# A change to a kernel

A Trainium2 kernel in Tile. Each change is traced through the code before it is run; then its result is given, and at the end why.

## The inputs

From the reference program:

~~~python
D_MODEL = 1024
BATCH = 1
SEQ = 512
DEPTH = 2
GRID_W = 64
CTX_LEN = 256
HEAD_DIM = 64
BRANCH_W = 256
N_BRANCH = 4
A_Q_HEADS = 4
A_KV_HEADS = 2
D_Q_HEADS = 4
D_KV_HEADS = 2
FNET_GROUPS = 4
SGU_GROUPS = 4
GROUP_W = 64
CHUNK = 128
Q_BLOCK = 128
WINDOW = 128
ROPE_BASE = 10000.0
EPS = 1e-6
KV_W = 128
IN_SIZES = (BRANCH_W, KV_W, KV_W, BRANCH_W,
            BRANCH_W, KV_W, KV_W, BRANCH_W,
            BRANCH_W, BRANCH_W,
            BRANCH_W, BRANCH_W, BRANCH_W)
IN_W = 9 * BRANCH_W + 4 * KV_W
kernel_name = "hybrid_prefix_dit_block"
_drawn_inputs = setup_inputs
def setup_inputs(seed: int = 0) -> dict:
    key = jax.random.key(seed)
    ks = jax.random.split(key, 24)
    f32 = jnp.float32
    nrm = lambda k, shape, s: jax.random.normal(k, shape, f32) * s
    return {
        'x': nrm(ks[0], (BATCH, SEQ, D_MODEL), 1.0),
        'c': nrm(ks[1], (BATCH, D_MODEL), 1.0),
        'ctx': nrm(ks[2], (BATCH, CTX_LEN, D_MODEL), 1.0),
        'c_ctx': nrm(ks[3], (D_MODEL,), 1.0),
        'norm_w': 1.0 + nrm(ks[4], (DEPTH, D_MODEL), 0.02),
        'w_ada': nrm(ks[5], (DEPTH, D_MODEL, 3 * D_MODEL), 0.5 * D_MODEL ** -0.5),
        'b_ada': nrm(ks[6], (DEPTH, 3 * D_MODEL), 0.02),
        'w_in': nrm(ks[7], (DEPTH, D_MODEL, IN_W), D_MODEL ** -0.5),
        'qn_a': 1.0 + nrm(ks[8], (DEPTH, HEAD_DIM), 0.02),
        'kn_a': 1.0 + nrm(ks[9], (DEPTH, HEAD_DIM), 0.02),
        'qn_d': 1.0 + nrm(ks[10], (DEPTH, HEAD_DIM), 0.02),
        'kn_d': 1.0 + nrm(ks[11], (DEPTH, HEAD_DIM), 0.02),
        'sink_d': nrm(ks[12], (DEPTH, D_Q_HEADS), 0.5),
        'w_fnet': nrm(ks[13], (DEPTH, FNET_GROUPS, GROUP_W, GROUP_W), GROUP_W ** -0.5),
        'w_sp': nrm(ks[14], (DEPTH, SGU_GROUPS, CHUNK, CHUNK), CHUNK ** -0.5),
        'b_sp': 1.0 + nrm(ks[15], (DEPTH, SGU_GROUPS, CHUNK), 0.02),
        'w_br': nrm(ks[16], (DEPTH, N_BRANCH, BRANCH_W, D_MODEL), BRANCH_W ** -0.5),
        'w_merge': nrm(ks[17], (DEPTH, D_MODEL, N_BRANCH * D_MODEL), D_MODEL ** -0.5),
        'b_merge': nrm(ks[18], (DEPTH, N_BRANCH * D_MODEL), 0.02),
        'w_out': nrm(ks[19], (DEPTH, D_MODEL, D_MODEL), D_MODEL ** -0.5),
    }
def setup_inputs(seed=0):
    import zlib
    import numpy as np
    out = dict(_drawn_inputs(seed))
    spreads = {}
    factors = {'ctx': 5.779,
     'norm_w': 8.0,
     'b_ada': 3.632,
     'qn_a': 8.0,
     'kn_a': 8.0,
     'qn_d': 8.0,
     'kn_d': 8.0,
     'sink_d': 8.0,
     'b_sp': 8.0,
     'b_merge': 8.0}
    for name, (base, spread) in spreads.items():
        noise = np.random.default_rng([zlib.crc32(name.encode()), seed]).standard_normal(out[name].shape)
        drawn = base * np.exp(spread * noise) if base else spread * noise
        out[name] = jnp.asarray(drawn.astype(out[name].dtype))
    for name, factor in factors.items():
        out[name] = (out[name] * factor).astype(out[name].dtype)
    return out
~~~

## The kernel

This version passes the check below. Parts that the changes do not touch are left out, as marked.

~~~python
import numpy as np
import concourse.bass as bass
from concourse import mybir
dt = mybir.dt
F32 = dt.float32
F32R = dt.float32r
BF16 = dt.bfloat16
AF = mybir.ActivationFunctionType
ALU = mybir.AluOpType
AX = mybir.AxisListType
P = 128
D = 1024
KT = 8
NL = 512
# ... lines 15 to 24 stand in the diff
(B_K1, B_K2, B_QA1, B_QA2, B_V0, B_V1, B_QD1, B_QD2, B_AZ, B_DZ, B_CV0, B_CV1,
 B_CU, B_CZ, B_BF, B_BZ) = (0, 1, 2, 3, 4, 5, 6, 7, 8, 10, 12, 13, 14, 16, 18, 20)
NBLK = 22
R_A, R_D, R_B, R_C = 0, 1, 2, 3
S_BADA, S_NORM, S_BM, S_QK, S_SINK, S_N = 0, 24, 32, 64, 70, 74
C_ID, C_BONE, C_N = (0, 128, 256)
def hybrid_trunk(tc, xt, cv, crow, win, wst, wkv, wm, wo, wada, wadat, sm, bsp, wsp, wfn, kc, krope, kmask,
                 kdft, dfl, dfc, out):
    nc = tc.nc
    V = nc.vector
    A = nc.scalar
    G = nc.gpsimd
    T = nc.tensor
    from contextlib import ExitStack
    with ExitStack() as es:
        def pool(name, bufs, space=bass.MemoryType.SB):
            return es.enter_context(tc.tile_pool(name=name, bufs=bufs, space=space))
        pc = pool("const", 1)
        pools = {"h": pool("h", 16), "k": pool("k", 10), "m": pool("m", 2), "z": pool("z", 4),
                 "yb": pool("yb", 8), "sc": pool("sc", 3), "p": pool("p", 3)}
        pq = pool("q", 4)
        pw = pool("w", 3)
# ... lines 47 to 52 left out
        def tl(tag, name, dtype=F32):
            return pools[tag].tile([P, NT], dtype, name=name, tag=tag)
        def quad(name):
            return pools["m"].tile([P, 4, NT], F32, name=name, tag="m")
        def bank(name, tag="mm"):
            return psum[tag].tile([P, 512], F32, name=name, tag=tag)
# ... lines 59 to 61 left out
        def run(g):
            for _ in g:
                pass
# ... lines 65 to 67 left out
        for kk in range(KT):
# ... lines 69 to 71 left out
            xin.append(xq[:, kk % 4])
        k = pc.tile([P, C_N], F32, name="kconst")
        nc.sync.dma_start(k, kc)
        smts, mods = [], []
        for l in range(DEPTH):
            smts.append(pc.tile([P, S_N], F32, name=f"sm{l}"))
            mods.append(pc.tile([P, 24, 2], F32, name=f"mod{l}"))
        nc.sync.dma_start(smts[0], sm[0])
        ident = k[:, C_ID:C_ID + P]
        bone = k[:, C_BONE:C_BONE + P]
        cth = pc.tile([P, KT, 2], F32, name="cth")
        A.activation(cth, craw, AF.Tanh, scale=0.5)
        V.tensor_scalar(cth, cth, 0.5, 0.5, op0=ALU.mult, op1=ALU.add)
        cpad = tl("k", "cpad")[:, :KT * 32].rearrange("p (k c) -> p k c", c=32)
# ... lines 86 to 138 stand in the diff
                T.matmul(d, wh, xh[:, c0:c1], start=first and op, stop=False)
                T.matmul(d, wh, xl[:, c0:c1], start=False, stop=False)
            for d, c0, c1, op, cl in dsts:
                T.matmul(d, wl, xh[:, c0:c1], start=False, stop=last and cl)
        def mmp(dsts, wh, wl, xs, k0, total):
            for d, c0, c1, op, cl in dsts:
                for i, (xh, xl) in enumerate(xs):
                    q = slice(i * P, (i + 1) * P)
                    mm3([(d, c0, c1, op, cl)], wh[:, q], wl[:, q], xh, xl, k0 + i == 0, k0 + i == total - 1)
                    yield 1.27 * (c1 - c0)
        def split(full, cs, name, tag):
            hi, lo = tl(tag, name + "h", F32R), tl(tag, name + "l", F32R)
            A.copy(hi[:, cs], full[:, cs])
            G.tensor_sub(lo[:, cs], full[:, cs], hi[:, cs].bitcast(F32))
            return hi, lo
        def rsqrt(y, v, t, cs):
            A.activation(y[:, cs], v[:, cs], AF.Abs_reciprocal_sqrt)
            A.activation(t[:, cs], y[:, cs], AF.Square)
            V.scalar_tensor_tensor(out=t[:, cs], in0=t[:, cs], scalar=-0.5, in1=v[:, cs],
                                   op0=ALU.mult, op1=ALU.mult)
# ... lines 159 to 167 left out
        def ada_tile(j):
            acc = bank(f"ada{j}", "t")
            for k0 in (0, 4):
                w = pq.tile([P, 4, 256], F32, name=f"aw{j}_{k0}", tag="q")
                nc.sync.dma_start(w, wada[j, :, k0:k0 + 4])
                for i in range(4):
                    c = 32 * i
                    T.matmul(acc[c:c + 32, :256], cpad[:, k0 + i, :], w[:, i],
                             start=(k0 == 0), stop=(k0 == 4), tile_position=(0, c))
            yield
            asb = tl("sc", f"asb{j}")
            A.copy(asb[:, :256], acc[:, :256])
            tp = bank(f"atp{j}", "t")
            for i in range(2):
                T.transpose(tp[:, i * P:(i + 1) * P], asb[:, i * P:(i + 1) * P], ident)
            red = small(f"ared{j}", 4).rearrange("p (i v) -> p i v", v=2)
            V.tensor_reduce(out=red, in_=tp[:, :2 * P].rearrange("p (i g c) -> p i c g", g=4, c=32)[:, :, 0:2, :],
                            op=ALU.add, axis=AX.X)
            V.tensor_tensor(out=mods[0][:, j:j + 9:8, :], in0=red,
                            in1=smts[0][:, S_BADA + j:S_BADA + j + 9:8].unsqueeze(2).to_broadcast([P, 2, 2]),
                            op=ALU.add)
            mk_a(0, slice(j, j + 1))
            yield
        def ada_rest(names):
            cb = []
            for v in range(2):
                for half in range(2):
                    t = tl("z", f"cb{v}{half}")
                    nc.scalar.dma_start(t[:, :512], crow[v:v + 1, half * 512:half * 512 + 512].to_broadcast([P, 512]))
                    cb.append(t)
            yield 3000
            for v in range(2):
                for half in range(2):
                    t = cb[2 * v + half]
                    th = tl("sc", f"cbt{v}{half}")
                    A.activation(th[:, :512], t[:, :512], AF.Tanh, scale=0.5)
                    V.scalar_tensor_tensor(out=t[:, :512], in0=th[:, :512], scalar=1.0, in1=t[:, :512],
                                           op0=ALU.add, op1=ALU.mult)
                    yield 1000
            macc = {}
            for l, j in names:
                if l not in macc:
                    macc[l] = pc.tile([P, 24, 2, 2], F32, name=f"macc{l}", tag="macc")
# ... lines 211 to 217 stand in the diff
                            scalar=0.0, op0=ALU.mult, op1=ALU.add, accum_out=macc[l][:, j, v, half:half + 1])
# ... lines 219 to 227 stand in the diff
        class Norm:
            def __init__(self, l, name, cs, tag):
                self.l, self.name, self.cs, self.tag = l, name, cs, tag
            def tiles(self):
                if self.tag == "m":
                    q = quad(f"nq{self.name}")
                    return [q[:, i] for i in range(4)]
                return [tl(self.tag, f"nq{i}{self.name}") for i in range(4)]
            def square(self, kk, x, on_pe=False):
                cs = self.cs
                if on_pe:
                    if kk == 0:
                        self.tiles_()
                    s = tl("yb", f"sq{self.name}{kk}")
                    A.activation(s[:, cs], x[:, cs], AF.Square)
# ... lines 243 to 257 left out
            def tiles_(self):
                acc, self.v, self.t, self.r = self.tiles()
                c0, c1 = self.cs.start, self.cs.stop
# ... lines 261 to 270 left out
            def rstd(self):
# ... lines 272 to 277 left out
                for q in self.parts:
                    rsqrt(self.r, self.v, self.t, q)
            def apply(self, kk, x, hi, lo):
                cs = self.cs
                t = tl("sc", f"hx{self.name}{kk}")
                for v, q0, q1 in ((0, max(cs.start, NC), cs.stop), (1, max(cs.start, 0), min(cs.stop, NC))):
                    if q0 < q1:
                        q, sh = slice(q0, q1), mods[self.l][:, kk, v:v + 1]
                        V.scalar_tensor_tensor(out=t[:, q], in0=x[:, q], scalar=amuls[self.l][:, kk, v:v + 1],
                                               in1=self.r[:, q], op0=ALU.mult, op1=ALU.mult)
                        A.activation(hi[:, q], t[:, q], AF.Identity, bias=sh)
                        V.scalar_tensor_tensor(out=lo[:, q], in0=t[:, q], scalar=sh, in1=hi[:, q].bitcast(F32),
                                               op0=ALU.add, op1=ALU.subtract)
        def htiles(l):
            return ([tl("h", f"hh{l}_{kk}", F32R) for kk in range(KT)],
                    [tl("h", f"hl{l}_{kk}", F32R) for kk in range(KT)])
        ALLC, LATC = slice(0, NT), slice(NC, NT)
        n0 = Norm(0, "0", ALLC, "k")
        for kk in range(KT):
# ... lines 297 to 304 stand in the diff
        wraws = []
        def wst_load(kk):
            wraws.append(tl("z", f"ws{kk}"))
            nc.sync.dma_start(wraws[kk][:, :512], wst[kk])
        run(ada_tile(0))
        for kk in range(KT):
            wst_load(kk)
            n0.apply(kk, xin[kk], hh[kk], hl[kk])
            if kk + 1 < KT:
                ada = ada_tile(kk + 1)
                next(ada)
                if kk:
                    run(ada)
            wh, wl = tl("yb", f"wsh{kk}", F32R), tl("yb", f"wsl{kk}", F32R)
            A.copy(wh[:, :512], wraws[kk][:, :512])
            G.tensor_sub(wl[:, :512], wraws[kk][:, :512], wh[:, :512].bitcast(F32))
            if kk == 0:
                lat4 = [bank(f"st{b}", "mm" if b < 3 else "o") for b in range(4)]
                ctx4 = pps.tile([P, 1024], F32, name="stc", tag="s")
            for b in range(4):
                ws = slice(b * P, (b + 1) * P)
                mm3([(lat4[b], NC, NT, True, True),
                     (ctx4[:, b * NC:(b + 1) * NC], 0, NC, b % 2 == 0, b % 2 == 1)],
# ... lines 328 to 334 stand in the diff
        nc.scalar.dma_start(mraw[:, :2 * P], kmask)
        V.tensor_copy(kb[:, P:], mraw[:, :2 * P])
        for l in range(DEPTH):
            last = l == DEPTH - 1
            WC = LATC if last else ALLC
            QT = [2, 3, 4, 5] + ([] if last else [0, 1])
            segs = [(NC, NT)] + ([] if last else [(0, NC)])
            smt, mod = smts[l], mods[l]
            bmh = pc.tile([P, 32], F32, name=f"bmh{l}", tag="bmh")
            V.tensor_scalar(bmh, smt[:, S_BM:S_BM + 32], 0.5, None, op0=ALU.mult)
            nsink = pc.tile([P, 4], F32, name=f"ns{l}")
            V.tensor_scalar(nsink, smt[:, S_SINK:S_SINK + 4], -1.0, None, op0=ALU.mult)
            def proj(name, cols=None):
                cols = cols or segs
                dst = [(bank(f"p{c0}_{name}{l}")[:, :c1 - c0], c0, c1, True, True) for c0, c1 in cols]
                for k0 in (0, 4):
                    wh, wl = wnext()
                    yield from mmp(dst, wh, wl, list(zip(hh, hl))[k0:k0 + 4], k0, KT)
                return [d[:3] for d in dst]
            def vproj(name, toks, sink):
                accs = [bank(f"v_{name}{l}_{i}", "o" if name == "v" and i == 0 else "mm") for i in toks[::2]]
                for pc_i in range(4):
                    wh, wl = wnext()
                    for i in range(2):
                        kk = pc_i * 2 + i
                        wv_h = wh[:, i * 256:(i + 1) * 256]
                        wv_l = wl[:, i * 256:(i + 1) * 256]
                        for j, t in enumerate(toks):
                            ts_ = slice(t * P, (t + 1) * P)
                            dst = accs[j // 2][:, (j % 2) * 256:(j % 2) * 256 + 256]
                            T.matmul(dst, hh[kk][:, ts_], wv_h, start=(kk == 0 and j % 2 == 0),
                                     stop=False)
                            T.matmul(dst, hh[kk][:, ts_], wv_l, start=False, stop=False)
                            T.matmul(dst, hl[kk][:, ts_], wv_h, start=False,
                                     stop=(kk == KT - 1 and j % 2 == 1))
                            if j % 2:
# ... lines 371 to 376 stand in the diff
                    if pairs:
                        self.s, self.t = (pq.tile([P, 2, NT], F32, name=f"st{i}{name}", tag="q") for i in range(2))
                    else:
                        q = quad(f"st{name}")
                        self.s, self.t = q[:, 0:2], q[:, 2:4]
                def take(self, i, parts):
                    for pst, q0, q1 in parts:
                        A.activation(self.s[:, i, q0:q1], pst, AF.Square)
                        V.tensor_scalar(self.t[:, i, q0:q1], pst, smt[:, self.col + i:self.col + i + 1], None,
                                        op0=ALU.mult)
                def finish(self):
                    cs, name = self.cs, self.name
                    s, t = self.s, self.t
# ... lines 390 to 395 stand in the diff
                    v = s[:, 1]
                    for q0 in range(cs.start, cs.stop, 512):
                        q1 = min(cs.stop, q0 + 512)
                        ss = bank(f"ss{name}{q0}", "t")
                        T.matmul(ss[:, :q1 - q0], bone, s[:, 0, q0:q1], start=True, stop=True)
                        V.tensor_scalar(v[:, q0:q1], ss[:, :q1 - q0], 1.0 / 64, EPS,
                                        op0=ALU.mult, op1=ALU.add)
# ... lines 403 to 405 left out
                    V.tensor_mul(t[:, :, cs], t[:, :, cs], both(r[:, cs]))
                    G.tensor_mul(s[:, 1, L], t[:, 1, L], sin)
                    V.tensor_mul(s[:, 0, L], t[:, 0, L], sin)
                    V.tensor_mul(t[:, :, L], t[:, :, L], both(cos))
                    V.tensor_add(t[:, 1, L], t[:, 1, L], s[:, 0, L])
                    V.tensor_sub(t[:, 0, L], t[:, 0, L], s[:, 1, L])
                    y = pools["m"].tile([P, 4, NT], F32R, name=f"y{name}", tag="m")
                    for i in (1, 0):
                        A.copy(y[:, i, cs], t[:, i, cs])
# ... lines 415 to 424 left out
            def stack_k(res, y, cs, br, name):
                for kv in range(2):
                    pair = []
                    src = 64 * br + 32 * kv
# ... lines 429 to 492 left out
            def transp(p, kts, tagn):
                pt = tl("p", f"pt{tagn}")
                for g0 in range(0, len(kts), 3):
                    g1 = min(len(kts), g0 + 3)
# ... lines 497 to 504 left out
            def attention(br, pace):
                QS = Q[br]
                units = [(kv, q, hd) for kv in range(2) for q in QT for hd in range(2)]
                nxt = scores(br, *units[0], QS)
                yield pace
                pts, f, o = [], None, None
                for i, (kv, q, hd) in enumerate(units):
                    cur = nxt
                    if i + 1 < len(units):
                        nxt = scores(br, *units[i + 1], QS)
# ... lines 515 to 519 left out
                    if q == 2:
                        f = tl("sc", f"yf{br}{kv}{l}")
                    if q in (0, 2):
                        o = bank(f"o{br}{kv}{q}{l}", "o")
                    kts = cur[1]
                    qi = (q - 2) % 6 % 4 if q >= 2 else q
                    dst = o[:, qi * P:(qi + 1) * P]
                    for j, kt_ in enumerate(kts):
                        for hx in range(2):
                            c0 = br * P + kv * 64
                            T.matmul(dst[64 * hx:64 * hx + 64, :], vt[kt_ // 3][:, kt_ % 3, c0:c0 + 64],
                                     pts[hx][:, j * P:(j + 1) * P], start=(j == 0),
                                     stop=(j == len(kts) - 1), tile_position=(0, 64 * hx))
                    pts = []
                    if q in (1, 5):
                        yield ("need", f"z{br}")
                        q0, q1 = (NC, NT) if q == 5 else (0, NC)
                        gate_out(f, o[:, :q1 - q0], Z[br][kv], q0, q1)
                    if q == QT[-1]:
# ... lines 539 to 553 stand in the diff
                        wh, wl = wnext()
                        yield from mmp(gd, wh, wl, list(zip(hh, hl))[k0:k0 + 4], k0, KT)
                    wh, wl = wnext()
                    yield from mmp(yd, wh, wl, yb, 0, 2)
                    g = tl("sc", f"g{l}{r}{j}")
                    if first:
                        if j % 4 == 0:
                            mq = quad(f"M{l}{j}")
                        M[j] = mq[:, j % 4]
                    dst = M[j] if first else g
                    for (gp, q0, q1, _, _), (yp, _, _, _, _) in reversed(list(zip(gd, yd))):
                        A.activation(g[:, q0:q1], gp, AF.Tanh, scale=0.5,
                                     bias=bmh[:, r * 8 + j:r * 8 + j + 1])
# ... lines 567 to 582 stand in the diff
                vt = [None, None]
            def vtiles():
                for i in range(2):
                    vt[i] = tl("k", f"vt{l}_{i}").rearrange("p (a b) -> p a b", b=256)
            def vsink(t, ap):
                A.copy(vt[t // 3][:, t % 3, :], ap)
            def qblock(br):
                rp = Rope(S_QK + 2 * br, WC, f"q{br}{l}", pairs=br == 0)
                for i in range(2):
                    p = yield from proj(f"q{br}{i}")
                    rp.take(i, p)
                RQ[br] = rp
            def zblock(br):
                yield from zproj(f"{br}", Z[br])
            U = []
            def uproj():
                u = pq.tile([P, 2, NT], F32, name=f"u{l}", tag="q")
                U.append(u)
# ... lines 601 to 635 left out
            def bproj():
# ... lines 637 to 641 left out
                fb = pq.tile([P, 2, NT], F32, name=f"fb{l}", tag="q")
# ... lines 643 to 650 left out
                a0, b0 = NC, NC + 256
# ... lines 652 to 661 left out
            def fnet():
# ... lines 663 to 675 left out
                fb = [tl("z", f"yf3{kk}{l}") for kk in range(2)]
                for tab, n, q0, mid0 in ((dfl, NL, NC, NC + 384), (dfc, NC, 0, P)):
                    if last and not q0:
                        continue
                    ys = []
                    for t in range(n // 256):
                        yp = bank(f"yp{l}{q0}{t}", "t")
                        for i in range(4):
                            half, kk = i // 2, i % 2
                            c0 = q0 + t * 256 + half * P
# ... lines 686 to 709 left out
                    for kk in range(2):
# ... lines 711 to 717 left out
                        parts = [(ev[:, 1:P], ac[:, cuts[-2]:cuts[-1]], st)]
# ... lines 719 to 729 left out
            flags = set()
# ... lines 731 to 738 left out
            def drive(main, filler):
                bal = 0
                for x in main:
                    if isinstance(x, tuple):
                        while x[1] not in flags:
                            assert next(filler) is not None
                        continue
                    bal += x
                    while bal > 0:
                        c = next(filler, None)
                        if c is None:
                            break
                        bal -= c
            def paced(g, x):
                for c in g:
                    yield x * c
            def mix(main, side, whole=True, every=1):
                for i, x in enumerate(main):
                    yield x
                    if i % every == 0:
                        next(side, None)
                if whole:
                    run(side)
            if l == 0:
                rk = Rope(S_QK + 4, ALLC, "k0")
                rq = Rope(S_QK, ALLC, "q00", pairs=True)
                for b in range(4):
                    (rk, rq)[b // 2].take(b % 2, [(lat4[b], NC, NT), (ctx4[:, b * NC:(b + 1) * NC], 0, NC)])
                vtiles()
                RQ = {0: rq}
# ... lines 769 to 774 stand in the diff
                while ("u" if l else "v") not in flags:
                    yield
                for br in range(2):
                    yield from stack_k(KS[br], *yk, br, f"{br}{l}")
                if l:
# ... lines 780 to 785 stand in the diff
            if l == 0:
                pre = [("v", lambda: mix(vproj("v", list(range(6)), vsink), sa, False))]
            else:
                pre = [("q0", lambda: mix(qblock(0), sa, False))]
            if l == 0:
                pre += [("stk", lambda: mix(uproj(), sa)), ("gmlp", gmlp)]
            else:
                pre += [("u", lambda: mix(uproj(), sa, False, 2)), ("stk", lambda: mix(gmlp(), sa, True, 1))]
# ... lines 794 to 800 stand in the diff
                yield ("need", "stk")
                yield from attention(0, pace)
                flags.add("a0")
                yield ("need", "z0")
                yield from attention(1, pace)
                flags.add("a1")
            drive(att(), filler)
            run(filler)
            if not last:
                adas = [(0, j) for j in range(16, 24)] + [(1, j) for j in range(24)]
# ... lines 811 to 820 stand in the diff
                e0, e1 = cols[0][0], cols[-1][1]
                xr = tl("sc", f"xr{l}{i}{e0}")
                nc.scalar.dma_start(xr[:, e0:e1], x2d[:, i, e0 - NC:e1 - NC] if last else xt[:, i, e0:e1])
                xn = use or xr
                def fin(acc, c0, c1):
                    for v, q0, q1 in ((1, c0, min(c1, NC)), (0, max(c0, NC), c1)):
                        if q0 < q1:
                            V.scalar_tensor_tensor(out=xn[:, q0:q1], in0=acc[:, q0 - c0:q1 - c0],
                                                   scalar=mod[:, 16 + i, v:v + 1], in1=xr[:, q0:q1],
                                                   op0=ALU.mult, op1=ALU.add)
                    if last:
                        nc.sync.dma_start(out[:, i, c0 - NC:c1 - NC], xn[:, c0:c1])
                if last and i == KT - 1:
                    ws = [wnext(), wnext()]
                    for a_ in accs:
                        for kk in range(KT):
                            w, q = ws[kk // 4], kk % 4
                            mm3([a_], w[0][:, q * P:(q + 1) * P], w[1][:, q * P:(q + 1) * P],
                                MH[kk], ML[kk], kk == 0, kk == KT - 1)
                        fin(*a_[:3])
                    return
                for k0 in (0, 4):
                    wh, wl = wnext()
                    yield from mmp(accs, wh, wl, list(zip(MH, ML))[k0:k0 + 4], k0, KT)
                for a_ in accs:
                    fin(*a_[:3])
            if last:
                for i in range(KT):
                    run(outp(i, [(NC, 512), (512, NT)] if i == KT - 1 else [(NC, NT)]))
# ... lines 850 to 856 stand in the diff
            for i in range(KT):
                drive(paced(outp(i, [c_a, c_b] if i < WHOLE else [c_a], xn[i]), SIDE), side)
                na.square(i, xn[i])
                if i < WHOLE:
                    spill(i)
            run(side)
            hh, hl = htiles(1)
            def ahead(kk):
                na.apply(kk, xn[kk], hh[kk], hl[kk])
            for i in range(WHOLE, KT):
                run(outp(i, [c_b], xn[i]))
                if i == WHOLE:
                    na.rstd()
                else:
                    ahead(i - WHOLE - 1)
                spill(i)
            l, last, smt = 1, True, smts[1]
            vtn = [tl("k", f"vt1_{i}").rearrange("p (a b) -> p a b", b=256) for i in range(2)]
            ka = [bank(f"ka{i}") for i in range(2)]
            va = [bank("va0"), bank("va1", "o")]
            kvb = pps.tile([P, 1024], F32, name="kvb", tag="s")
            def kv(kk, dk, dv, toks):
                wh, wl = wnext()
# ... lines 880 to 915 left out
def _shape_constants():
# ... lines 917 to 924 left out
    krope = np.concatenate([np.tile(np.cos(ang), (4, 1)), np.tile(np.sin(ang), (4, 1))], 1).astype(f)
# ... lines 926 to 931 left out
    th = 2 * np.pi * ((c[:, None] * c[None, :]) % 64) / 64
    kdft = np.concatenate([np.kron(np.eye(2), np.cos(th)), np.kron(np.eye(2), np.sin(th))], 1).astype(f)
    m = np.arange(P)
    def cos(n, e):
        return np.cos(2 * np.pi * ((m[:, None] * e[None, :]) % n) / n) / np.sqrt(n * 64.0)
    def sin(n, e):
# ... lines 938 to 944 left out
def _layouts(x, c, ctx, c_ctx, norm_w, w_ada, b_ada, w_in, qn_a, kn_a, qn_d, kn_d, sink_d,
             w_fnet, w_sp, b_sp, w_br, w_merge, b_merge, w_out):
    f = np.float32
    L = DEPTH
    xall = np.concatenate([ctx[0], x[0]], 0)
    xt = xall.T.reshape(KT, P, NT).transpose(1, 0, 2)
    crow = np.stack([c[0], c_ctx], 0)
# ... lines 952 to 968 left out
    win = np.empty((L, NBLK, P, 1024), f)
# ... lines 970 to 973 left out
    wkv = w_in[1][:, np.concatenate([cols[B_K1], cols[B_K2], av + r, dv + r])].reshape(KT, P, 512)
# ... lines 975 to 979 left out
    wm = np.concatenate([g, y], 4).reshape(L, 4, KT, P, 1280)
    wo = w_out.reshape(L, KT, P, KT, P).transpose(0, 3, 2, 1, 4).reshape(L, KT, P, 1024)
# ... lines 982 to 996 left out
    for kk in range(2):
        for h in range(2):
            wfn[:, kk, 64 * h:64 * h + 64, 64 * h:64 * h + 64] = w_fnet[:, 2 * kk + h]
    kc, krope, kmask, kdft, dfl, dfc = _shape_constants()
# ... lines 1001 to 1004 left out
def kernel(**inputs):
# ... lines 1006 to 1011 left out
    for name in _ORDER:
        a = np.ascontiguousarray(arrs[name])
        arrays[f"in_{name}_dram"] = a
        args.append(nc.dram_tensor(f"in_{name}_dram", a.shape, mybir.dt.from_np(a.dtype),
                                   kind="ExternalInput").ap())
    args.append(nc.dram_tensor("out_0_dram", (P, KT, NL), F32, kind="ExternalOutput").ap())
# ... lines 1018 to 1022 left out
~~~

## The check

Each version is built for the chip and then run in the instruction-level simulator with its race detector on. The run must end, and the outputs must be finite and agree with the reference within bounds. A version can fail by a data race, a semaphore race, a deadlock, NaN or inf, wrong values, a read of memory that it has not written, or a refusal by the build. The simulator fills memory that was never written with NaN and refuses most reads of bytes that still belong to an earlier tile. Tile gives a tile its slot at its first write; tiles of one tag take their slots in the order in which the code first writes them, while other ready work may be reordered; a deadlock over slots is found when the kernel is built.

## Change 1, to the kernel above

~~~diff
--- before.py
+++ after.py
@@ -15,10 +15,10 @@
 NC = 256
 NT = NL + NC
 DEPTH = 2
-PACE = (4500, 4000)
+PACE = (3250, 3250)
 STK = 1000
 WHOLE = 4
-LOADS, W_RAW, W_HI, W_LO = 5, 3, 3, 3
+LOADS, W_RAW, W_HI, W_LO = 5, 6, 3, 3
 SIDE = 0.42
 EPS = 1e-6
 NEG = -1.0e30
@@ -86,53 +86,104 @@
         V.memset(cpad, 0.0)
         V.tensor_mul(cpad[:, :, 0:2], cth, craw)
         x2d = pd.tile([P, KT, NL], F32, name="x2d")
+        TAB = []
         STQ = nc.sync
         cnt = [0]
+        loads, raws, items = [], {}, []
+        def load(src, n):
+            loads.append((src, n))
+            return len(loads) - 1
+        def item(k, n, prep=None, get=None, on_v=None):
+            items.append((k + 1, n, prep, get or (lambda: raws[k][:, :n]), on_v))
+        def pieces(ps):
+            for src, n in ps:
+                item(load(src, n), n)
         def blocks(l, *bs):
-            return [(win[l, b, :, h * 512:h * 512 + 512], 512) for b in bs for h in range(2)]
+            pieces([(win[l, b, :, h * 512:h * 512 + 512], 512) for b in bs for h in range(2)])
         def merged(l, r):
-            return [(wm[l, r, j, :, c0:c0 + n], n) for j in range(KT) for c0, n in ((0, 512), (512, 512), (1024, 256))]
+            pieces([(wm[l, r, j, :, c0:c0 + n], n) for j in range(KT) for c0, n in ((0, 512), (512, 512), (1024, 256))])
+        def merged_s(l, r):
+            def parts(j):
+                return [(wm[l, r, j, :, :512], 512), (wm[l, r, j, :, 512:1024], 512)]
+            def four(j):
+                (a, b), (c, d) = parts(j), parts(j + 4)
+                return [a, b, c, d]
+            ids = [[load(*x) for x in four(0)]]
+            ys = []
+            for j in range(4):
+                more = four(j + 1) if j < 3 else []
+                y0 = load(wm[l, r, j, :, 1024:], 256)
+                nxt = [load(*x) for x in more[:1]]
+                y1 = load(wm[l, r, j + 4, :, 1024:], 256)
+                nxt += [load(*x) for x in more[1:]]
+                ids.append(nxt)
+                ys.append((y0, y1))
+            for j in range(4):
+                a11, a12, a21, a22 = ids[j]
+                s1 = []
+                def prep(a11=a11, a12=a12, a21=a21, a22=a22, s1=s1):
+                    t = tl("p", f"s1_{a11}")[:, :512]
+                    V.tensor_add(t, raws[a21], raws[a22])
+                    G.tensor_sub(raws[a21], raws[a11], raws[a21])
+                    V.tensor_sub(raws[a11], t, raws[a11])
+                    G.tensor_sub(raws[a12], raws[a12], raws[a11])
+                    s1.append(t)
+                item(a11, 512, on_v=False)
+                item(a12, 512, on_v=True)
+                item(a22, 512, prep, lambda k=a11: raws[k], on_v=False)
+                item(a22, 512, None, lambda k=a21: raws[k], on_v=l == 1)
+                item(a22, 512, None, lambda s1=s1: s1[0], on_v=False)
+                item(ys[j][0], 256, on_v=False)
+                item(a22, 512, None, lambda k=a12: raws[k], on_v=True)
+                item(a22, 512, on_v=False)
+                item(ys[j][1], 256, on_v=False)
         def outw(l, j0=0):
-            return [(wo[l, j, :, h * 512:h * 512 + 512], 512) for j in range(j0, KT) for h in range(2)]
-        plan, both = [], [0, 0]
+            pieces([(wo[l, j, :, h * 512:h * 512 + 512], 512) for j in range(j0, KT) for h in range(2)])
+        both = [0, 0]
         for l in range(DEPTH):
             if l == 0:
-                plan += blocks(l, B_V0, B_V1)
+                blocks(l, B_V0, B_V1)
             else:
-                plan += 2 * [(wkv[kk], 512) for kk in range(KT)]
-                both[1] = len(plan)
-                plan += blocks(l, B_QA1, B_QA2)
-            plan += blocks(l, B_CU, B_CU + 1, B_CV0, B_CV1, B_CZ, B_CZ + 1, B_QD1, B_QD2, B_AZ, B_AZ + 1)
-            plan += merged(l, R_C) + blocks(l, B_DZ, B_DZ + 1, B_BF, B_BF + 1, B_BZ, B_BZ + 1)
+                pieces(2 * [(wkv[kk], 512) for kk in range(KT)])
+                both[1] = len(items)
+                blocks(l, B_QA1, B_QA2)
+            blocks(l, B_CU, B_CU + 1, B_CV0, B_CV1, B_CZ, B_CZ + 1, B_QD1, B_QD2, B_AZ, B_AZ + 1)
+            merged(l, R_C)
+            blocks(l, B_DZ, B_DZ + 1, B_BF, B_BF + 1, B_BZ, B_BZ + 1)
             for r in (R_A, R_D, R_B):
-                plan += merged(l, r)
-            plan += outw(l)
+                merged_s(l, r)
+            outw(l)
             if l == 0:
-                both[0] = len(plan)
-                plan += outw(l, WHOLE)
-        loaded, ready = [], []
+                both[0] = len(items)
+                outw(l, WHOLE)
+        ready, prepped = [], [0]
         def wload(upto):
-            while len(loaded) < min(upto, len(plan)):
-                i = len(loaded)
-                src, n = plan[i]
-                raw = pw.tile([P, 512], F32, name=f"wr{i}", tag="wraw", bufs=W_RAW)
-                nc.sync.dma_start(raw[:, :n], src)
-                loaded.append(raw)
+            for k in range(len(raws), min(upto, len(loads))):
+                src, n = loads[k]
+                raws[k] = pw.tile([P, 512], F32, name=f"wr{k}", tag="wraw", bufs=W_RAW)
+                nc.sync.dma_start(raws[k][:, :n], src)
         def wround(upto):
-            while len(ready) < min(upto, len(plan)):
+            while len(ready) < min(upto, len(items)):
                 i = len(ready)
-                n, raw = plan[i][1], loaded[i]
+                _, n, _, get, on_v = items[i]
+                raw = get()
                 hi = pw.tile([P, 512], F32R, name=f"wh{i}", tag="whi", bufs=W_HI)
                 lo = pw.tile([P, 512], F32R, name=f"wl{i}", tag="wlo", bufs=W_LO)
-                A.copy(hi[:, :n], raw[:, :n])
-                on_v = i % 3 == 0 if both[0] <= i < both[1] else i % 3 == 2 and i >= 24
-                (V if on_v else G).tensor_sub(lo[:, :n], raw[:, :n], hi[:, :n].bitcast(F32))
+                A.copy(hi[:, :n], raw)
+                if on_v is None:
+                    on_v = i % 3 == 0 if both[0] <= i < both[1] else i % 3 == 2 and i >= 24
+                (V if on_v else G).tensor_sub(lo[:, :n], raw, hi[:, :n].bitcast(F32))
                 ready.append((hi, lo))
         def wnext():
             i = cnt[0]
             cnt[0] += 1
-            wload(i + LOADS)
+            wload(max(k for k, *_ in items[i:i + LOADS]))
             wround(i + 2)
+            while prepped[0] < min(i + 3, len(items)):
+                prep = items[prepped[0]][2]
+                if prep:
+                    prep()
+                prepped[0] += 1
             return ready[i]
         def mm3(dsts, wh, wl, xh, xl, first, last):
             for d, c0, c1, op, cl in dsts:
@@ -211,7 +262,7 @@
                 for half in range(2):
                     w = tl("p", f"at{l}_{j}_{half}")
                     nc.sync.dma_start(w[:, :512], wadat[l, j, :, half * 512:half * 512 + 512])
-                    for v in range(2):
+                    for v in range(1 if l and j >= 16 else 2):
                         junk = tl("sc", f"aj{l}_{j}_{half}{v}")
                         V.tensor_tensor_reduce(
                             out=junk[:, :512], in0=w[:, :512], in1=cb[2 * v + half][:, :512], scale=0.5,
@@ -219,9 +270,10 @@
                     yield 1000
                 if j in (7, 15, 23):
                     s = slice(j - 7, j + 1)
-                    V.tensor_add(mods[l][:, s, :], macc[l][:, s, :, 0], macc[l][:, s, :, 1])
-                    V.tensor_tensor(out=mods[l][:, s, :], in0=mods[l][:, s, :],
-                                    in1=smts[l][:, S_BADA + j - 7:S_BADA + j + 1].unsqueeze(2).to_broadcast([P, 8, 2]),
+                    nv = 1 if l and j == 23 else 2
+                    V.tensor_add(mods[l][:, s, :nv], macc[l][:, s, :nv, 0], macc[l][:, s, :nv, 1])
+                    V.tensor_tensor(out=mods[l][:, s, :nv], in0=mods[l][:, s, :nv],
+                                    in1=smts[l][:, S_BADA + j - 7:S_BADA + j + 1].unsqueeze(2).to_broadcast([P, 8, nv]),
                                     op=ALU.add)
                 if j == 15:
                     mk_a(l, slice(0, 8))
@@ -297,8 +349,6 @@
             n0.square(kk, xin[kk], on_pe=True)
         n0.rstd()
         kb = pc.tile([P, 3 * P], BF16, name="kbf")
-        rt_ = pc.tile([P, 2 * NL], F32, name="krope")
-        cos, sin = rt_[:, :NL], rt_[:, NL:]
         identb, mprev, mnext = kb[:, :P], kb[:, P:2 * P], kb[:, 2 * P:]
         hh, hl = htiles(0)
         lat4, ctx4 = [], None
@@ -328,7 +378,6 @@
                     wh[:, ws], wl[:, ws], hh[kk], hl[kk], kk == 0, kk == KT - 1)
             if kk == 0:
                 run(ada)
-        nc.sync.dma_start(rt_, krope)
         nc.sync.dma_start(smts[1], sm[1])
         V.tensor_copy(kb[:, :P], ident)
         mraw = tl("sc", "mraw")
@@ -371,6 +420,13 @@
                                 yield 650
                 for j, t in enumerate(toks):
                     sink(t, accs[j // 2][:, (j % 2) * 256:(j % 2) * 256 + 256])
+            def tables(name):
+                if not TAB:
+                    for i in range(2):
+                        t = tl("z", f"rt{i}{name}")
+                        nc.scalar.dma_start(t[:, :NL], krope[:, i * NL:(i + 1) * NL])
+                        TAB.append(t[:, :NL])
+                return TAB
             class Rope:
                 def __init__(self, col, cs, name, pairs=False):
                     self.col, self.cs, self.name = col, cs, name
@@ -390,6 +446,7 @@
                     L = LATC
                     def both(ap):
                         return ap.unsqueeze(1).to_broadcast([P, 2, ap.shape[-1]])
+                    cos, sin = tables(name)
                     V.tensor_add(s[:, 0, cs], s[:, 0, cs], s[:, 1, cs])
                     yield
                     r = tl("sc", f"r{name}")
@@ -539,15 +596,14 @@
                         YB[br].append(split(f, WC, f"yb{br}{kv}{l}", "yb"))
             M = [None] * KT
             MH, ML = [None] * KT, [None] * KT
-            def merge(r, first=False, final=False, ctag="mm"):
+            def merge(r, first=False):
                 yb = YB[r]
-                mlp = mq = None
                 for j in range(KT):
                     g_l = bank(f"gl{l}{r}{j}")
                     y_l = bank(f"yl{l}{r}{j}")
                     gd, yd = [(g_l, NC, NT, True, True)], [(y_l, NC, NT, True, True)]
                     if not last:
-                        gyc = bank(f"gc{l}{r}{j}", ctag)
+                        gyc = bank(f"gc{l}{r}{j}")
                         gd.append((gyc[:, :NC], 0, NC, True, False))
                         yd.append((gyc[:, NC:], 0, NC, False, True))
                     for k0 in (0, 4):
@@ -567,16 +623,93 @@
                         V.scalar_tensor_tensor(out=dst[:, q0:q1], in0=g[:, q0:q1], scalar=1.0, in1=yp,
                                                op0=ALU.add, op1=ALU.mult)
                     if not first:
-                        (V if final else G).tensor_add(M[j][:, WC], M[j][:, WC], g[:, WC])
+                        G.tensor_add(M[j][:, WC], M[j][:, WC], g[:, WC])
+            HN = (WC.stop - WC.start) // 2
+            H1, H2 = slice(WC.start, WC.start + HN), slice(WC.start + HN, WC.stop)
+            BO = {}
+            def combos():
+                t23 = [[[tl("k", f"T{n}{part}{i}{l}", F32R) for i in range(2)] for part in "hl"] for n in (2, 3)]
+                t4 = [pq.tile([P, 2, NT], F32R, name=f"T4{part}{l}", tag="q") for part in "hl"]
+                def at(ts, kk):
+                    return [t[kk // 2][:, (kk % 2) * HN:(kk % 2) * HN + HN] for t in ts]
+                for n in (11, 21, 22, 1, 2, 3, 4):
+                    BO[n] = []
+                for kk in range(4):
+                    fa, fb = tl("sc", f"fa{l}{kk}"), tl("p", f"fb{l}{kk}")
+                    for f, k_ in ((fa, kk), (fb, kk + 4)):
+                        (V if f is fa else G).tensor_add(f[:, WC], hh[k_][:, WC].bitcast(F32), hl[k_][:, WC].bitcast(F32))
+                    V.tensor_sub(fa[:, H1], fa[:, H2], fa[:, H1])
+                    V.tensor_sub(fa[:, H2], fb[:, H2], fa[:, H2])
+                    V.tensor_sub(fb[:, H2], fb[:, H2], fa[:, H1])
+                    V.tensor_sub(fb[:, H1], fb[:, H1], fb[:, H2])
+                    one = [hh[kk][:, H2], hl[kk][:, H2]]
+                    two, three = at(t23[0], kk), at(t23[1], kk)
+                    four = [t[:, kk // 2, (kk % 2) * HN:(kk % 2) * HN + HN] for t in t4]
+                    for n, (hi, lo), src in ((2, two, fb[:, H2]), (3, three, fa[:, H2]), (1, one, fa[:, H1]),
+                                             (4, four, fb[:, H1])):
+                        A.copy(hi, src)
+                        (G if n < 3 else V).tensor_sub(lo, src, hi.bitcast(F32))
+                        BO[n].append((hi, lo))
+                    BO[11].append((hh[kk][:, H1], hl[kk][:, H1]))
+                    BO[21].append((hh[kk + 4][:, H1], hl[kk + 4][:, H1]))
+                    BO[22].append((hh[kk + 4][:, H2], hl[kk + 4][:, H2]))
+                    yield
+            def block(dst, n, start):
+                wh, wl = wnext()
+                for i, (xh, xl) in enumerate(BO[n]):
+                    q = slice(i * P, (i + 1) * P)
+                    T.matmul(dst, wh[:, q], xh, start=start and i == 0, stop=False, skip_group_check=True)
+                    T.matmul(dst, wh[:, q], xl, start=False, stop=False, skip_group_check=True)
+                    T.matmul(dst, wl[:, q], xh, start=False, stop=i == 3, skip_group_check=True)
+                    yield 1.27 * HN
+            def branch(r, j, tags):
+                y_l = bank(f"yl{l}{r}{j}", tags[0])
+                yd = [(y_l, NC, NT, True, True)]
+                if not last:
+                    yd.append((bank(f"yc{l}{r}{j}", tags[1])[:, :NC], 0, NC, True, True))
+                wh, wl = wnext()
+                yield from mmp(yd, wh, wl, YB[r], 0, 2)
+                return yd
+            def merge_s(r, final=False):
+                for j in range(4):
+                    z, x, y = (bank(f"{n}{l}{r}{j}")[:, :HN] for n in "zxy")
+                    g0, g1 = (tl("sc", f"g{l}{r}{i}") for i in (j, j + 4))
+                    bias = [bmh[:, r * 8 + i:r * 8 + i + 1] for i in (j, j + 4)]
+                    def gate(i, jj, g, yd):
+                        for yp, q0, q1, _, _ in reversed(yd):
+                            V.scalar_tensor_tensor(out=g[:, q0:q1], in0=g[:, q0:q1], scalar=1.0, in1=yp,
+                                                   op0=ALU.add, op1=ALU.mult)
+                        (V if final else G).tensor_add(M[jj][:, WC], M[jj][:, WC], g[:, WC])
+                    yield from block(z, 11, True)
+                    A.copy(g0[:, H1], z)
+                    yield from block(x, 21, True)
+                    V.tensor_add(g0[:, H1], x, g0[:, H1])
+                    A.activation(g0[:, H1], g0[:, H1], AF.Tanh, scale=0.5, bias=bias[0])
+                    yield from block(z, 2, False)
+                    A.copy(g1[:, H1], z)
+                    yield from block(y, 3, True)
+                    yield from block(z, 1, False)
+                    A.copy(g1[:, H2], z)
+                    V.tensor_add(g1[:, H2], y, g1[:, H2])
+                    yd = yield from branch(r, j, ("o", "t"))
+                    yield from block(z, 22, False)
+                    A.activation(g0[:, H2], z, AF.Tanh, scale=0.5, bias=bias[0])
+                    gate(0, j, g0, yd)
+                    yield from block(y, 4, False)
+                    V.tensor_add(g1[:, H1], y, g1[:, H1])
+                    A.activation(g1[:, WC], g1[:, WC], AF.Tanh, scale=0.5, bias=bias[1])
+                    yd = yield from branch(r, j + 4, ("t", "o"))
+                    gate(1, j + 4, g1, yd)
                     if final:
-                        hi = tl("k", f"MH{l}{j}", F32R)
-                        if j % 2 == 0:
-                            mlp = pq.tile([P, 2, NT], F32R, name=f"ML{l}{j}", tag="q")
-                        lo = mlp[:, j % 2, :]
-                        A.activation(hi[:, WC], M[j][:, WC], AF.Copy, scale=0.5)
-                        V.scalar_tensor_tensor(out=lo[:, WC], in0=M[j][:, WC], scalar=0.5,
-                                               in1=hi[:, WC].bitcast(F32), op0=ALU.mult, op1=ALU.subtract)
-                        MH[j], ML[j] = hi, lo
+                        if j:
+                            lq = pq.tile([P, 2, NT], F32R, name=f"ML{l}{j}", tag="q")
+                        for i, jj in enumerate((j, j + 4)):
+                            hi = tl(("yb", "k", "p", "k")[j], f"MH{l}{jj}", F32R)
+                            lo = lq[:, i, :] if j else tl("yb", f"ML{l}{jj}", F32R)
+                            A.activation(hi[:, WC], M[jj][:, WC], AF.Copy, scale=0.5)
+                            V.scalar_tensor_tensor(out=lo[:, WC], in0=M[jj][:, WC], scalar=0.5,
+                                                   in1=hi[:, WC].bitcast(F32), op0=ALU.mult, op1=ALU.subtract)
+                            MH[jj], ML[jj] = hi, lo
             KS, Q = {0: [], 1: []}, {0: [], 1: []}
             Z, YB = {r: [] for r in range(4)}, {r: [] for r in range(4)}
             if l == 0:
@@ -769,6 +902,7 @@
             else:
                 rk, RQ = NEXT, {}
             def stacks_a():
+                TAB.clear()
                 yk = yield from rk.finish()
                 if l == 0:
                     yq = yield from RQ[0].finish()
@@ -780,6 +914,7 @@
                     yq = yield from RQ[0].finish()
                 yield from stack_q(Q[0], *yq, f"0{l}")
             def stacks_d():
+                TAB.clear()
                 yq = yield from RQ[1].finish()
                 yield from stack_q(Q[1], *yq, f"1{l}")
             sa, sd = stacks_a(), stacks_d()
@@ -794,7 +929,7 @@
             filler = seq(pre + [
                 ("q1", lambda: qblock(1)), ("z0", lambda: mix(zblock(0), sd)),
                 ("mc", lambda: merge(R_C, first=True)), ("z1", lambda: zblock(1)),
-                ("b", bproj), ("ma", ("a0", lambda: merge(R_A))),
+                ("b", bproj),
             ])
             pace = PACE[l]
             def att():
@@ -811,10 +946,11 @@
                 side = seq([("fnet", fnet), ("ada", lambda: ada_rest(adas))])
             else:
                 side = seq([("fnet", fnet)])
-            drive(paced(merge(R_D, ctag="o"), SIDE), side)
-            while "fnet" not in flags:
-                next(side)
-            drive(paced(merge(R_B, final=True, ctag="o"), SIDE), side)
+            run(combos())
+            for r in (R_A, R_D, R_B):
+                while r == R_B and "fnet" not in flags:
+                    next(side)
+                drive(paced(merge_s(r, final=r == R_B), SIDE), side)
             def outp(i, cols, use=None):
                 accs = [(bank(f"ow{l}{i}{c0}", "mm" if c1 - c0 > 256 else "t")[:, :c1 - c0], c0, c1, True, True)
                         for c0, c1 in cols]
@@ -850,7 +986,7 @@
                 continue
             c_a, c_b = (0, 512), (512, NT)
             na, nb = Norm(1, "1a", slice(*c_a), "m"), Norm(1, "1b", slice(*c_b), "m")
-            xn = [tl("yb", f"xn{i}") for i in range(KT)]
+            xn = [tl("yb" if i < 4 else "z", f"xn{i}") for i in range(KT)]
             def spill(i):
                 nb.square(i, xn[i])
                 nc.scalar.dma_start(x2d[:, i, :], xn[i][:, NC:])
~~~

### Trace

1. Hunks in order.
 - Constants: `PACE` falls, `W_RAW` goes from 3 to 6.
 - Weight stream: `plan` becomes `loads`/`items`; `merged_s` adds `prep` sums in tag `wraw` and a `p` tile `s1_*`.
 - `ada_rest`: for l=1, j>=16, only v=0 is computed.
 - `krope` moves from a const tile to two `z` tiles made by `tables`.
 - `merge` serves R_C only. `combos`, `block`, `branch` and `merge_s` do R_A, R_D and R_B. They use tags `k`, `q`, `sc`, `p`, `yb` and banks `mm`, `o`, `t`.
 - `TAB.clear()` is added twice; `ma` leaves the filler.
 - The merge loop is rewritten; `xn[4..7]` move to `z`.

2. Algebra of the seven products. With a11, a12 of output j and a21, a22 of j+4, `prep` gives t = a21+a22 = S1, then a21 := a11-a21 = S3, a11 := S1-a11 = S2, a12 := a12-S2 = S4. `combos` gives fa[H1] = b12-b11 = T1, fa[H2] = b22-b12 = T3, fb[H2] = b22-T1 = T2, fb[H1] = b21-T2 = -T4. Then z = P1, x = P2, g0[H1] = P1+P2 = C11. z gains S2·T2, copied to g1[H1]; y = S3·T3; z gains S1·T1, and g1[H2] = z+y = C22. z gains S4·b22 = C12; y gains a22·(-T4), so g1[H1] = C21. All four agree with the seven-product scheme, sign included.

3. Is the item order the consumption order? Items per j: a11, a12, S2, S3, S1, y_j, S4, a22, y_{j+4}. `merge_s` calls 11, 21, 2, 3, 1, branch, 22, 4, branch. They match, nine each.

4. Can `prep` overwrite a11 before it is rounded? Let j's first item be i0. `wround(i+2)` at i=i0 has issued items i0 and i0+1; the `prepped` loop then reaches i0+2 and calls `prep`. S2 is rounded at `wnext` i0+1, after it. `wload(max(...))` covers items i0..i0+4, whose bound includes a22, so all four raws exist by then. Tile orders the in-place writes behind the reads.

5. `wraw` with six slots. Loads run a11 a12 a21 a22 y0 a11' y1 a12' a21' a22'. The first six fill it. y1 takes a11's slot after item 2 and a12' takes a21's after item 3; a21' follows item 5, a22' item 6. y1 is item 8 and a22' feeds the next prep, so no load waits on an item behind itself. At the last j `more` is empty. This closes.

6. `hh[kk][:, H2]`, kk<4, is overwritten with T1. Its first reader, `fa`'s add, comes earlier in code. Later users 11, 21 and 22 take hh[kk] H1 and hh[kk+4] H1/H2. The filler has run to its end before `run(combos())`, so every printed projection using hh is done. Closed for the printed lines.

7. PSUM. z, x and y are 384 (l=0) or 256 (l=1) fp32 columns, each inside one 2 KiB bank. z starts once and later blocks pass `start=False`. The Trainium skill's PSUM page says a matmul without `first_mm` adds where the bits are set and that engine reads do not change them; the same page allows a synchronised read of a partial sum, and Tile synchronises the `A.copy` of z. `branch` puts lat and ctx in separate banks, each with its own start, so neither clears the other's bits.

8. Tag `k`, 10 slots: T2 and T3 take 8, MH1/MH5 take 2. MH3/MH7 need two more, and block(z,2) and block(y,3) of j=3 in R_B, earlier in code, end T tiles. Tag `q`: T4h, T4l, ML1, ML2 make four once `bf` and `gt` have gone with fnet, which is forced before R_B; ML3 follows the last block(y,4). Tag `p`: MH2 and MH6 hold two, and s1 and the ada weights rotate through the third.

9. Tag `yb`, 8 slots. After attention, YB[0] and YB[1] hold 8, since R_A no longer runs in the filler. fnet's YB[3], if also in `yb`, waits for merge R_A to finish. Can that wait close a cycle? ada's cb tiles take four `z` slots; yf3 may hold two until its split, and `th` in `sc` precedes later g tiles. A cycle needs fnet plus about 5000 of cost within R_A before the last g1. R_A yields about 4·17500 = 70000, times 0.42 = 29500; the last g1 falls near 24500. fnet would have to cost under about 19500. Its yields and split are in lines left out, so the cycle is not established.

10. `xn[4..7]` in `z` need the cb tiles released, so ada must be nearly done by outp(4..6). Three merges offer 88500 and four whole outp about 13000. fnet may therefore cost up to roughly 30000, after which the slots are free. The order then holds, again resting on the unprinted fnet cost.

11. `tables`: `finish` fetches cos and sin before the first use, by DMA into [:, :512] of each `z` tile. `stacks_a` clears at its start, so l=1 cannot reuse l=0's handles; `stacks_d` clears again. The readers take exactly L-width operands.

12. MH0, MH4, ML0, ML4 take four `yb` while YB[3] holds four; `xn[0..3]` follow YB[3]'s release. Eight in all.

13. ada, l=1, j>=16: the sums read `macc[:, s, :1]`, all written; the last layer's `fin` has only c0>=NC and so uses v=0. No unwritten read.

14. Space: raws add 3·2 KiB, krope gives back 4 KiB, a net 2 KiB; the total cannot be formed from the printed lines.

15. Operands: new GpSimd operations touch SBUF only; PSUM reads are on Vector and Scalar, one PSUM input each.

16. Weighing: the algebra, rounding order and slot rotation close. The riskiest new access is `prep` overwriting a raw tile, closed by `wround(i+2)` ahead of the `prepped` loop. A slot deadlock among `sc`, `z` and `yb` around fnet and ada is the remaining possibility, unproven by the printed lines. The forecast is a pass, with D the main alternative.

Verdict before the run: it passes the check (chance of passing: 66 in 100).

### Result

The version deadlocked.

~~~text
DeadlockException: Deadlock detected!
Tile bmh1_8238 (needed by I-8239, InstTensorScalarPtr from kernel.py::393) is waiting for a slot of tag 'bmh' of pool 'const' (bufs=1); all of that tag's slots are held by bmh0_675.
Tile yb300h_4620 (needed by I-4622, InstTensorCopy from kernel.py::202) is waiting for a slot of tag 'yb' of pool 'yb' (bufs=8); all of that tag's slots are held by yb000h_2235, yb000l_2236, yb010h_2898, yb010l_2899, yb100h_3769, yb100l_3770, yb110h_4284, yb110l_4285.
Tile cb10_4632 (needed by I-4633, InstDMACopy from kernel.py::247) is waiting for a slot of tag 'z' of pool 'z' (bufs=4); all of that tag's slots are held by cb00_4628, cb01_4630, yf300_4413, yf310_4414.
Tile at0_17_1_4923 (needed by I-4924, InstDMACopy from kernel.py::264) is waiting for a slot of tag 'p' of pool 'p' (bufs=3); all of that tag's slots are held by at0_16_0_4816, at0_16_1_4857, at0_17_0_4895.
Tile wh85_5027 (needed by I-5029, InstTensorCopy from kernel.py::172) is waiting for a slot of tag 'whi' of pool 'w' (bufs=3); all of that tag's slots are held by wh80_4910, wh82_4957, wh84_5003.
Tile wr82_5135 (needed by I-5136, InstDMACopy from kernel.py::164) is waiting for a slot of tag 'wraw' of pool 'w' (bufs=6); all of that tag's slots are held by wr75_4828, wr77_4973, wr78_4975, wr79_5025, wr80_5053, wr81_5055.
If the tiles on a line above must be live at the same time, raise bufs= for their tag or give some of them another tag.
  line 1154, in kernel: with _tile.TileContext(nc) as tc:
~~~

## Trying a fix

Step 9 describes this cycle but leaves it open. yb300h_4620 needs YB[0] slots, cb10_4632 needs yf300's, and R_A's g tiles queue behind cb10's cbt10 in tag sc. wh80 to wh84 then stay held. ada must start only after R_A is written.

~~~diff
--- before.py
+++ after.py
@@ -944,9 +944,12 @@
             if not last:
                 adas = [(0, j) for j in range(16, 24)] + [(1, j) for j in range(24)]
-                side = seq([("fnet", fnet), ("ada", lambda: ada_rest(adas))])
+                side = seq([("fnet", fnet)])
             else:
                 side = seq([("fnet", fnet)])
             run(combos())
             for r in (R_A, R_D, R_B):
+                if r == R_D and not last:
+                    run(side)
+                    side = seq([("ada", lambda: ada_rest(adas))])
                 while r == R_B and "fnet" not in flags:
                     next(side)
~~~

R_A can now finish and free YB[0], then the split frees yf300 and cb10 gets its slot, with no cbt tile ahead of R_A's g tiles. The new risk is a late ada: its 71000 meets about 59000 from R_D and R_B plus 13100 from four outp calls, just before xn[4] needs z. That margin is thin, and layer 1's left-out lines may hide another fault, so a pass is only somewhat likelier than not. Chance of passing: 66 in 100.

The patched version passed the check.

The pass confirms that starting ada after R_A removes the cycle and cures the fault; the patched version was not run on a chip. It gives up ada's overlap with R_A. "ada must start only after R_A" is too strong: separate slots for the cb tiles would also break this cycle by the printed code. "wh80 to wh84 then stay held" is false: `whi` holds wh80, wh82 and wh84. The `sc` link is read from the code, and the pass does not test it alone.

## Why change 1 failed

Tiles of one tag are first written in the order of the code, so a tile can be stuck behind an earlier one of its tag whose input cannot arrive, even while a slot is free. That decides the case for tag `sc`. Before the change, `merge(R_A)` ran in the filler, ahead of fnet. The R_A branch tiles were therefore free before the fnet split asked for `yb`, and no R_A gate tile stood behind ada's tiles.

On a chip. The build stops while the instructions are being ordered, so no program exists and nothing reaches a chip.

The trace in hindsight. Step 9 reached the right place and let it go. It asked "Can that wait close a cycle?", then made the answer depend on `fnet` costing under about 19500, and ended "the cycle is not established". Its 70000 total and 0.42 scaling recount correctly. What it did not weigh is that the failing version's order leaves no protection. `side = seq([("fnet", fnet), ("ada", ...)])` starts alongside R_A, four `cb` and two `yf3` tiles share four `z` slots, and all eight `yb` slots belong to branches not yet merged. Safety rested on `fnet` being slow enough to push `ada_rest` past R_A, and a margin of that kind should have weighed towards a deadlock.

Step 8 followed tag `p` only for R_B, where MH2 and MH6 hold two slots, and that count stands in the patched version. It did not look at `p` during R_A, where three `at0_*` tiles can fill all three slots, each held until its v=1 reduction. Step 16's claim that slot rotation closes is false, though the same step named the right tags, `sc`, `z` and `yb`, as the remaining risk. Steps 9 and 12 also call fnet's tiles `YB[3]`: that is R_C's entry, already merged in the filler, and `merge_s(R_B)`, which waits for fnet, reads `YB[2]`. The slip changes no slot count.

To carry over. When a change moves a consumer (here the R_A merge) later, so that it interleaves with side work, list which tiles it now keeps alive, and follow each side tile's slot wait back to that consumer, including first-write order within shared tags. A pacing estimate that rests on a cost not counted does not rule such a cycle out.
